# A change to a kernel

A Trainium2 kernel in raw Bass. Each change is traced through the code before it is run; then its result is given, and at the end why.

## The inputs

From the reference program:

~~~python
D_MODEL = 2048
BATCH = 1
SEQ = 256
DEPTH = 1
ATT_HEAD_DIM = 128
ATT_HEADS_PER_GROUP = 8
DILATION_GROUPS = ((128, 1), (512, 4), (2048, 16))
N_ATT_GROUPS = len(DILATION_GROUPS)
ATT_GROUP_WIDTH = ATT_HEADS_PER_GROUP * ATT_HEAD_DIM
ROPE_DIM = ATT_HEAD_DIM // 4
ROPE_THETA = 500000.0
ATT_BLOCK = 128
RET_HEADS = 8
RET_QK_DIM = D_MODEL // 16
RET_V_DIM = 2 * RET_QK_DIM
RET_CHUNK = 128
RET_ROT_BASE = 10000.0
N_EXPERT_GROUPS = 4
EXPERTS_PER_GROUP = 8
N_EXPERTS = N_EXPERT_GROUPS * EXPERTS_PER_GROUP
TOP_K = 2
EXPERT_HIDDEN = D_MODEL // 4
MOE_BLOCK = 128
ALPHA = (2.0 * DEPTH) ** 0.25
BETA = (8.0 * DEPTH) ** -0.25
LN_EPS = 1e-5
NEG_INF = -1e30
IN_SPLITS = (N_ATT_GROUPS * ATT_GROUP_WIDTH,) * 3 + (RET_HEADS * RET_QK_DIM,) * 2 + (RET_HEADS * RET_V_DIM,) * 2 + (D_MODEL,) * 2
IN_WIDTH = sum(IN_SPLITS)
kernel_name = "hybrid_dilated_attn_retention_hmoe_deepnorm"
_drawn_inputs = setup_inputs
def setup_inputs(seed: int = 0) -> dict:
    key = jax.random.key(seed)
    ks = jax.random.split(key, 17)
    f32 = jnp.float32
    L, D = DEPTH, D_MODEL
    nrm = lambda k, shape, scale: jax.random.normal(k, shape, f32) * scale
    return {
        "x": nrm(ks[0], (BATCH, SEQ, D), 1.0),
        "positions": jnp.broadcast_to(jnp.arange(SEQ, dtype=jnp.int32), (BATCH, SEQ)),
        "w_in": nrm(ks[1], (L, D, IN_WIDTH), D ** -0.5),
        "w_branch_attn": nrm(ks[2], (L, ATT_GROUP_WIDTH, D), ATT_GROUP_WIDTH ** -0.5),
        "w_branch_ret": nrm(ks[3], (L, RET_HEADS * RET_V_DIM, D), (RET_HEADS * RET_V_DIM) ** -0.5),
        "w_out": nrm(ks[4], (L, D, D), BETA * D ** -0.5),
        "ln1_scale": 1.0 + nrm(ks[5], (L, D), 0.02),
        "ln1_bias": nrm(ks[6], (L, D), 0.02),
        "w_group_router": nrm(ks[7], (L, D, N_EXPERT_GROUPS), D ** -0.5),
        "b_group_router": nrm(ks[8], (L, N_EXPERT_GROUPS), 0.01),
        "w_expert_router": nrm(ks[9], (L, N_EXPERT_GROUPS, D, EXPERTS_PER_GROUP), D ** -0.5),
        "b_expert_router": nrm(ks[10], (L, N_EXPERT_GROUPS, EXPERTS_PER_GROUP), 0.01),
        "w_expert_gate": nrm(ks[11], (L, N_EXPERTS, D, EXPERT_HIDDEN), D ** -0.5),
        "w_expert_up": nrm(ks[12], (L, N_EXPERTS, D, EXPERT_HIDDEN), D ** -0.5),
        "w_expert_down": nrm(ks[13], (L, N_EXPERTS, EXPERT_HIDDEN, D), BETA * EXPERT_HIDDEN ** -0.5),
        "ln2_scale": 1.0 + nrm(ks[14], (L, D), 0.02),
        "ln2_bias": nrm(ks[15], (L, D), 0.02),
    }
def setup_inputs(seed=0):
    import zlib
    import numpy as np
    out = dict(_drawn_inputs(seed))
    spreads = {}
    factors = {'b_group_router': 18.636, 'b_expert_router': 8.0, 'ln2_scale': 7.768, 'ln2_bias': 7.664}
    for name, (base, spread) in spreads.items():
        noise = np.random.default_rng([zlib.crc32(name.encode()), seed]).standard_normal(out[name].shape)
        drawn = base * np.exp(spread * noise) if base else spread * noise
        out[name] = __import__('jax').numpy.asarray(drawn.astype(out[name].dtype))
    for name, factor in factors.items():
        out[name] = (out[name] * factor).astype(out[name].dtype)
    return out
~~~

## The kernel

This version passes the check below. Parts that the changes do not touch are left out, as marked.

~~~python
import math
from contextlib import ExitStack
import numpy as np
import concourse.bass as bass
from concourse import mybir
F32 = mybir.dt.float32
F32R = mybir.dt.float32r
I32 = mybir.dt.int32
ALU = mybir.AluOpType
ACT = mybir.ActivationFunctionType
AX_X = mybir.AxisListType.X
P = 128
SEQ = 256
TOK = SEQ // P
D = 2048
KD = D // P
CH = 512
# ... lines 18 to 20 left out
HEADS = 8
HH = HEADS // 2
# ... lines 23 to 27 left out
NE, NGRP, EPG = 32, 4, 8
HID = 512
KH = HID // P
ROWS = 64
ASSIGN = SEQ * 2
MORE = ASSIGN // ROWS
ALPHA = 2.0 ** 0.25
# ... lines 35 to 65 left out
READ = {c: TPC * c + TPC - 1 + LAG for c in range(NC)}
# ... lines 67 to 89 left out
KQ = 8
UNITS = 6
GU = 4
KB2 = KH // (UNITS - GU)
QS = KD // KQ
# ... lines 95 to 98 left out
ROUTER_AT = (3, 4, 5, 6, 7, 8, 9)
WR_LOADS = 1 + NGRP + 2 * 2 + 2
Z_TURN = {10: 0, 18: 1, 26: 2}
Z_COPY = {n + 2: j for n, j in Z_TURN.items()}
# ... lines 103 to 109 stand in the diff
NI = ROT_A + ROT_R
C_FIRST = C_INV + NI
C_TRI = C_FIRST
C_QS = C_TRI + P
C_KS = C_QS + 2 * TOK * HH
C_MASK = C_KS + 2 * TOK * HH
C_END = C_MASK + KEYS
# ... lines 117 to 124 left out
def constants():
    t = np.arange(P)
    first = np.zeros((P, C_END), np.float32)
    col = C_MASK
    for tile in range(TOK):
        q = tile * P + t[:, None]
        k = np.arange((tile + 1) * P)[None, :]
        for window, dilation in GROUPS:
            ok = (k <= q) & (q - k <= window) & ((q - k) % dilation == 0)
            first[:, col:col + k.size] = np.where(ok, 0.0, NEG)
            col += k.size
    first[:, C_ID:C_ID + P] = np.eye(P)
    first[:, C_TRI:C_TRI + P] = t[:, None] <= t[None, :]
    inv_a = 500000.0 ** (-np.arange(0, 2 * ROT_A, 2) / (2 * ROT_A))
    inv_r = 10000.0 ** (-np.linspace(0.0, 1.0, ROT_R))
    first[:, C_INV:C_INV + NI] = np.concatenate([inv_a, inv_r])
# ... lines 141 to 158 left out
def build(nc, x, positions, w_in, w_branch_attn, w_branch_ret, w_out, ln1_scale, ln1_bias,
# ... lines 160 to 163 left out
    def at(name, kb, shape, dtype=F32):
        return nc.alloc_sbuf_tensor_at(name, [P, *shape], dtype, offset=base + int(kb * KB) // 32 * 32)
# ... lines 166 to 181 left out
    OT = at("OT", 156, [HEADS, SEQ])
    RT = at("RT", 164, [2 * HEADS, SEQ])
# ... lines 184 to 190 left out
    ON = at("ON", 203.2, [TOK, DH])
# ... lines 192 to 197 left out
    SUM = at("SUM", 206.8, [TOK])
    RS = at("RS", 206.85, [TOK])
    EPS = at("EPS", 207.75, [TOK])
    BST = at("BST", 206.9, [TOK, 6])
    MV = at("MV", 206.95, [TOK, 2])
# ... lines 203 to 212 left out
    RH = at("RH", 0, [2 * HEADS, SEQ], F32R)
    RL = at("RL", 16, [2 * HEADS, SEQ], F32R)
    OH = at("OH", 132, [HEADS, SEQ], F32R)
    OL = at("OL", 140, [HEADS, SEQ], F32R)
# ... lines 217 to 219 left out
    Z = at("Z", 180, [TOK, D])
    XC = at("XC", 176, [TOK, CH])
    W = at("W", 80, [UNITS, 8 * CH])
# ... lines 223 to 233 left out
    LSB = at("LSB", 202.05, [2, KD])
# ... lines 235 to 237 left out
    XG = at("XG", 60, [2 * CH])
# ... lines 239 to 242 left out
    NHF = at("NHF", 202.75, [TOK])
# ... lines 244 to 267 left out
    LATER = at("LATER", 57, [2, TOK, NE])
    AC = small("AC", [TOK, NE])
    CUM = small("CUM", [TOK, NE])
# ... lines 271 to 284 left out
    XE = at("XE", 32, [2, KD, ROWS])
# ... lines 286 to 288 left out
    HT = at("HT", 46, [KH, ROWS])
    YH = at("YH", 48, [2 * CH], F32R)
    YL = at("YL", 52, [2 * CH], F32R)
    S1B = at("S1B", 40, [D])
    B1B = at("B1B", 48, [D])
    S2B = at("S2B", 64, [D])
    B2B = at("B2B", 72, [D])
    DIAG = at("DIAG", 56, [2, 2 * TOK, P])
    HIT = at("HIT", 56, [2, SEQ])
    HITW = at("HITW", 58, [2, SEQ])
# ... lines 299 to 310 stand in the diff
    PST, PNS = 0, NE
    def sem(name):
        return ctx.enter_context(nc.semaphore(name))
    raw_landed = [sem(f"raw_landed{i}") for i in range(RING)]
    hi_done, lo_done, tile_used = sem("hi_done"), sem("lo_done"), sem("tile_used")
    sums_read = sem("sums_read")
    x_landed = [sem(f"x_landed{q}") for q in range(4)]
    warm_ready = sem("warm_ready")
    pos_landed, c_landed, m_landed = sem("pos_landed"), sem("c_landed"), sem("m_landed")
    x_turned, x_high, x_low, red_done, trig_done = (sem("x_turned"), sem("x_high"), sem("x_low"),
                                                    sem("red_done"), sem("trig_done"))
    nat_ready, rotated, g_used = sem("nat_ready"), sem("rotated"), sem("g_used")
    turned, turn_read = sem("turned"), sem("turn_read")
    scored, masked, exped = sem("scored"), sem("masked"), sem("exped")
    p_turned, pt_act, pt_dve, o_done, o_norm = (sem("p_turned"), sem("pt_act"), sem("pt_dve"),
                                                sem("o_done"), sem("o_norm"))
    r_scored, r_masked, r_done, r_stats, r_rstd, r_norm, r_turned, r_read = (
        sem("r_scored"), sem("r_masked"), sem("r_done"), sem("r_stats"), sem("r_rstd"),
        sem("r_norm"), sem("r_turned"), sem("r_read"))
    b_high, b_low, m_ready, m_turned, m_read = (sem("b_high"), sem("b_low"), sem("m_ready"),
                                                sem("m_turned"), sem("m_read"))
    y_read, xc_landed, z_done = sem("y_read"), sem("xc_landed"), sem("z_done")
    m_high, m_low = sem("m_high"), sem("m_low")
    rc_landed, wr_landed, ln_stats, ln_rstd, nmr_ready = (
        sem("rc_landed"), sem("wr_landed"), sem("ln_stats"), sem("ln_rstd"), sem("nmr_ready"))
    router_ready, cc_sums, cc_read, z3_done, zt_turned, zt_read, lg_sums = (
        sem("router_ready"), sem("cc_sums"), sem("cc_read"), sem("z3_done"), sem("zt_turned"), sem("zt_read"),
        sem("lg_sums"))
    z_norm = sem("z_norm")
    placed, diag_ready, row_sums, row_read = sem("placed"), sem("diag_ready"), sem("row_sums"), sem("row_read")
    g_max, g_exp, v_diff, v_exp, assigned, counted, val_ready, row_done, table_ready = (
        sem("g_max"), sem("g_exp"), sem("v_diff"), sem("v_exp"), sem("assigned"), sem("counted"),
        sem("val_ready"), sem("row_done"), sem("table_ready"))
    sel_ready, gathered, xg_stored, xe_turned, xe_stored = (sem("sel_ready"), sem("gathered"), sem("xg_stored"),
                                                            sem("xe_turned"), sem("xe_stored"))
    w_landed = [sem(f"w_landed{c}") for c in range(UNITS)]
    wodd_landed = [sem(f"wodd_landed{c}") for c in range(2)]
    gu_used, d_used, w_ready = sem("gu_used"), sem("d_used"), sem("w_ready")
    tanh_done, h_ready, h_turned, ht_ready = sem("tanh_done"), sem("h_ready"), sem("h_turned"), sem("ht_ready")
    y_act, y_dve, g_ready, spread, added = (sem("y_act"), sem("y_dve"), sem("g_ready"),
                                            sem("spread"), sem("added"))
# ... lines 352 to 357 stand in the diff
    w_a_k = w_branch_attn.rearrange("l (k p) n -> p (l k) n", p=P)
    w_r_k = w_branch_ret.rearrange("l (k p) n -> p (l k) n", p=P)
# ... lines 360 to 365 stand in the diff
    def load_tile(eng, tile, i, src):
        eng.wait_ge(lo_done, tile + 1)
        eng.dma_start(RAW[:, i % RING], src).then_inc(raw_landed[i % RING], 16)
    def split_high(act, tile, i, turn):
        act.wait_ge(raw_landed[i % RING], (turn + i // RING) * 16 + 16)
        act.wait_ge(tile_used, tile + 1)
        act.activation(WH[:, i % RING], RAW[:, i % RING], ACT.Copy).then_inc(hi_done, 1)
# ... lines 373 to 376 left out
    def multiply_tile(pe, tile, i, high, low, k0, bank, first, last):
        pe.wait_ge(lo_done, tile + RING + 1)
        for j in range(KT):
            for t in range(TOK):
                hs, ls = (s[:, k0 + j, t * P:(t + 1) * P] for s in (high, low))
                wh, wl = WH[:, i % RING, j], WL[:, i % RING, j]
                end = last and j == KT - 1
                pe.matmul(PS[:, bank + t], hs, wh, start=first and j == 0, stop=False)
                pe.matmul(PS[:, bank + t], hs, wl, start=False, stop=False)
# ... lines 386 to 391 stand in the diff
        def load_x(q):
            sp.dma_start(XN[:, :, q * CH:(q + 1) * CH], x_rows[:, :, q * CH:(q + 1) * CH]).then_inc(x_landed[q], 16)
        sp.sem_inc(lo_done, RING)
        sp.dma_start(CST[:, 0:C_FIRST], consts[:, 0:C_FIRST]).then_inc(c_landed, 16)
        for half in range(2):
            for c, (_, _, col, step) in enumerate(CHUNKS):
                for i in range(TPC):
                    load_tile(sp, half * TILES + c * TPC + i, i,
                              w_in_k[:, KT * i:KT * i + KT, half * step + col:half * step + col + CH])
                    if half == 0 and c == 0:
                        if i < 4:
                            load_x(i)
                        if i == 3:
                            sp.dma_start(POSI[:], positions.rearrange("b (t p) -> p (b t)", p=P),
                                         allow_slow_non_contiguous=True).then_inc(pos_landed, 16)
# ... lines 407 to 421 stand in the diff
                if not isinstance(item, int) or item > 1:
                    sp.wait_ge(gu_used, (item - 1) * GU + (c + 1))
                sp.dma_start(dst, w[:, bass.ds(expert, 1), 0, :].rearrange("p e n -> p (e n)")).then_inc(landed, 16)
        def load_second(item, expert):
            for c in (2, 3):
                load_slot(item, expert, c)
        def load_last_down(expert):
            sp.wait_ge(gu_used, (NE - 1) * GU + 2)
            for c in range(GU, UNITS):
# ... lines 431 to 439 stand in the diff
                sp.wait_ge(tile_used, T2 + RING)
                sp.dma_start(WSG[:].rearrange("p j (b g) -> p j b g", b=4),
                             w_group_router.rearrange("l (j p b) g -> p (l j) b g", p=P, b=4),
                             allow_slow_non_contiguous=True).then_inc(wr_landed, 16)
            elif m <= NGRP:
# ... lines 445 to 459 left out
        for n in range(BR):
# ... lines 461 to 464 left out
            if n in EARLY:
# ... lines 466 to 469 left out
                load_slot(0, 0, EARLY[n])
        for n in range(OUT):
# ... lines 472 to 479 left out
            if n == 11:
                sp.wait_ge(m_turned, 8)
                sp.dma_start(RC[:], route_consts).then_inc(rc_landed, 16)
# ... lines 483 to 489 stand in the diff
        load_first(1, 1, True)
        load_first(2, 2, False)
        load_second(1, 1)
        def load_pair(i):
            for n in range(2):
# ... lines 495 to 497 left out
                load_down(2 * i + (n + 1), (i + 1) * 2 if n else 2 * i + 1)
        with sp.Fori(0, NE // 2 - 2) as i:
# ... lines 500 to 502 left out
        sp.wait_ge(gu_used, NE * GU + 2)
        sp.dma_start(S2B[:], ln2_scale.broadcast_to((P, D))).then_inc(s2_landed, 16)
        sp.dma_start(B2B[:], ln2_bias.broadcast_to((P, D))).then_inc(s2_landed, 16)
        sp.wait_ge(table_ready, 1)
        n_more = sp.value_load(ITAB[0:1, MORE:MORE + 1], min_val=0, max_val=MORE)
        with sp.If(n_more > 0):
            with sp.Fori(0, MORE) as i:
                with sp.If(i < n_more):
                    sp.wait_ge(d_used, (NE + 1) * (UNITS - GU))
# ... lines 512 to 522 stand in the diff
        pe.sem_inc(gu_used, GU)
        pe.sem_inc(d_used, UNITS - GU)
        def keep_busy(bank, count, ones, zeros):
# ... lines 526 to 530 left out
        def turn_x(b):
# ... lines 532 to 535 left out
            for k in (2 * b, 2 * b + 1):
                for t in range(TOK):
                    c0 = (k % 2) * SEQ + t * P
                    mm = pe.transpose(PS[:, 2 + b % X_BANKS, c0:c0 + P], XN[:, t, k * P:(k + 1) * P], ident)
# ... lines 540 to 586 left out
        def ret_values(half, h):
# ... lines 588 to 591 left out
            for t in range(TOK):
                for k in range(t + 1):
                    c0 = t * P if k == 0 else SEQ
# ... lines 595 to 735 left out
        def gather(item):
            pe.wait_ge(sel_ready, item * TOK + TOK)
            for t in range(TOK):
                if isinstance(item, int) and item == 0:
                    pe.wait_ge(z_norm, t + 1)
                for n in range(2):
                    for m in range(2):
                        c0 = (2 * m + n) * CH
                        mm = pe.matmul(PS[m * ROWS:(m + 1) * ROWS, 2 + n], SEL[:, t], ZN[:, t, c0:c0 + CH],
                                       start=t == 0, stop=t == 1)
            mm.then_inc(gathered, 1)
        def turn_rows(item):
            pe.wait_ge(xg_stored, item + 1)
            for k in range(KQ):
                mm = pe.transpose(PS[:, 4 + k // 4, k % 4 * P:(k % 4 + 1) * P],
                                  XG[:].rearrange("p (c k) -> p k c", k=KQ)[:, k], rid)
            mm.then_inc(xe_turned, 1)
        def gate_up(item, q, rows, odd=False, more=False):
            pe.wait_ge(xe_stored, item * QS + (q + 1))
            for m in range(2):
                if q:
                    pe.wait_ge(w_landed[2 + m], item * 16 + 16)
                elif odd:
                    pe.wait_ge(wodd_landed[m], item * 8 + 8)
                else:
                    pe.wait_ge(w_landed[m], item * 16 - 14 * 16 if more else item * 8 + 16)
            for j in range(KQ):
                k = KQ * q + j
                for m in range(2):
                    w = WODD[m][:] if odd and q == 0 else W[:, 2 * q + m]
                    mm = pe.matmul(PS[m * ROWS:(m + 1) * ROWS, 0], rows[:, k, 0:ROWS],
                                   w[:, j * HID:(j + 1) * HID], start=k == 0, stop=k == KD - 1)
            mm.then_inc(gu_used, 2)
        def turn_hidden(item):
            for b in range(KH):
                mm = pe.transpose(PS[:, 1, b * ROWS:(b + 1) * ROWS],
                                  HB[0:ROWS].rearrange("p (c b) -> p b c", b=KH)[:, b],
                                  RC[0:ROWS, R_ID:R_ID + ROWS])
            mm.then_inc(h_turned, 1)
        def turn_hidden_more(item):
            pe.wait_ge(h_ready, item + 1)
            for b in range(KH):
                mm = pe.matmul(PS[:, 1, b * ROWS:(b + 1) * ROWS],
                               HB[0:ROWS].rearrange("p (c b) -> p b c", b=KH)[:, b],
                               RC[0:ROWS, R_ID:R_ID + ROWS], start=True, stop=True)
            mm.then_inc(h_turned, 1)
        def down(item, blocks, first=False, last=False, more=False):
            slot = 0 if last else GU
# ... lines 784 to 802 stand in the diff
                pe.wait_ge(added, item * 4 + (2 * t + n + 1))
                for part, y, ready in ((0, YH, y_act), (1, YL, y_dve)):
# ... lines 805 to 811 stand in the diff
        def take(item):
            return XE[:, item % 2]
        gather(0)
        keep_busy(0, 1, rid, RC[:, R_IOTA:R_IOTA + CH])
        turn_rows(0)
        keep_busy(0, 2, rid, RC[:, R_IOTA:R_IOTA + CH])
        gate_up(0, 0, take(0))
        gather(1)
        gate_up(0, 1, take(0))
        turn_rows(1)
        pe.wait_ge(h_ready, 1)
        gate_up(1, 0, take(1), odd=True)
        turn_hidden(0)
        gather(2)
# ... lines 826 to 829 left out
        gate_up(1, 1, take(1))
        pe.wait_ge(val_ready, 1)
        pe.wait_ge(row_read, 2)
        pe.matmul(PS[0:1, 6, 0:MORE], VAL[:, 0:1], rid[:, 0:MORE], start=True, stop=True)
        pe.matmul(PS[0:1, 6, MORE:MORE + 1], VAL[:, 1:2], rid[:, 0:1], start=True,
# ... lines 835 to 875 stand in the diff
    def _(act):
        act.sem_inc(tile_used, RING)
        act.sem_inc(sums_read, 1)
        act.sem_inc(turn_read, 1)
        def high_x(b):
            act.wait_ge(x_turned, b + 1)
            act.activation(XH[:, 2 * b:2 * b + 2].rearrange("p k n -> p (k n)"), PS[:, 2 + b % X_BANKS],
                           ACT.Copy).then_inc(x_high, 1)
        def read_chunk(half, c):
            kind, g, _, _ = CHUNKS[c]
            act.wait_ge(tile_used, half * TILES + TPC * (c + 1) + RING)
            src = PS[:, pair(half, c):pair(half, c) + 2]
            if c in NATS:
# ... lines 889 to 891 left out
                elif before:
                    act.wait_ge(g_used, half * len(GRS) + GRS.index(before[-1]) + 1)
                if kind == "gr":
                    act.activation(TH[:], src, ACT.Tanh, scale=0.5)
                act.activation(NAT[:], src, ACT.Copy).then_inc(nat_ready, 1)
            elif kind == "va":
                act.activation(VA[:, g], src, ACT.Copy).then_inc(sums_read, 1)
            elif kind == "vr":
                act.activation(VR[:, g], src, ACT.Copy).then_inc(sums_read, 1)
            else:
                dst = GT[:, half:half + 1, g // 2, :, (g % 2) * CH:(g % 2 + 1) * CH]
                act.activation(dst.rearrange("p o t n -> p (o t) n"), src, ACT.Tanh,
                               scale=0.5).then_inc(sums_read, 1)
        def read_turn(half, n, kind, a, t):
            act.wait_ge(turned, half * NT + n + 1)
            if kind == "head":
                dst = OT[:, half * HH + a:half * HH + a + 1].rearrange("p o n -> p (o n)")
                src = PS[:, TB, 0:SEQ]
            else:
# ... lines 911 to 913 left out
                src = PS[:, TB].rearrange("p (h n) -> p h n", h=HH)
            act.activation(dst, src, ACT.Copy).then_inc(turn_read, 1)
        def att_exp(half, h):
            act.wait_ge(masked, half * HH + h + 1)
            act.activation(SM[:, 0:NG * P], SM[:, 0:NG * P], ACT.Exp, bias=NM[:, 0:1],
                           accum_out=SUM[:, 0:1])
            act.activation(SM[:, NG * P:KEYS], SM[:, NG * P:KEYS], ACT.Exp, bias=NM[:, 1:2],
                           accum_out=SUM[:, 1:2]).then_inc(exped, 1)
        def att_pt(half, h):
            act.wait_ge(p_turned, half * HH + h + 1)
            act.activation(PT[:, NG * P:KEYS], PS[:, S1:S2 + 1].rearrange("p b n -> p (b n)")[:, 0:NG * SEQ],
                           ACT.Copy).then_inc(pt_act, 1)
        def ret_read(half, h):
            act.wait_ge(r_turned, half * HH + h + 1)
            act.activation(RT[:, half * 2 * HH + 2 * h:half * 2 * HH + 2 * h + 2].rearrange("p f n -> p (f n)"), PS[:, S2],
                           ACT.Copy).then_inc(r_read, 1)
        def branch_high(q):
            for k in (2 * q, 2 * q + 1):
                high, src = (OH[:, k], OT[:, k]) if k < HEADS else (RH[:, k - HEADS], RT[:, k - HEADS])
                act.activation(high, src, ACT.Copy).then_inc(b_high, 1)
# ... lines 934 to 962 left out
        def read_merged(j, t):
            act.wait_ge(m_turned, TOK * j + t + 1)
            act.activation(MT[:, 4 * j:4 * j + 4, t * P:(t + 1) * P],
                           PS[:, S0 + t].rearrange("p (b n) -> p b n", b=4),
                           ACT.Copy, scale=0.5).then_inc(m_read, 1)
        def merged_high(q):
            for k in (2 * q, 2 * q + 1):
                act.activation(MH[:, k], MT[:, k], ACT.Copy).then_inc(m_high, 1)
# ... lines 971 to 984 left out
        for n in range(OUT):
# ... lines 986 to 992 left out
            if n in Z_COPY:
# ... lines 994 to 996 left out
                for t in range(TOK):
                    act.activation(ZTJ[t][:], PS[:, 6 + t], ACT.Copy).then_inc(zt_read, 1)
        for t in range(TOK):
            act.wait_ge(zt_turned, 3 * TOK + t + 1)
            act.activation(ZT3[:, t], PS[:, 6 + t], ACT.Copy).then_inc(zt_read, 1)
        act.wait_ge(nmr_ready, 1)
        for t in range(TOK):
            act.activation(ZN[:, t], Z[:, t], ACT.Identity, bias=NMR[:, t:t + 1],
                           scale=RSTD1[:, t:t + 1]).then_inc(z_norm, 1)
# ... lines 1006 to 1009 left out
        def hidden_tanh(item):
            act.wait_ge(gu_used, item * GU + 2 * GU)
            if isinstance(item, int):
                act.wait_ge(scaled, 1)
            act.activation(TG[0:ROWS], PS[0:ROWS, 0], ACT.Tanh, scale=0.5).then_inc(tanh_done, 1)
        def rows_copy(item):
            act.wait_ge(gathered, item + 1)
            for n in range(2):
                last = act.activation(XG[:, n * CH:(n + 1) * CH], PS[:, 2 + n], ACT.Copy)
            last.then_inc(xg_stored, 1)
        def rows_scaled(item, buf):
            act.wait_ge(xe_turned, item + 1)
            for j in range(QS):
                for k in range(KQ):
                    c0, at_k = k % 4 * P + j * ROWS, KQ * j + k
                    last = act.activation(XE[:, buf, at_k], PS[:, 4 + k // 4, c0:c0 + ROWS], ACT.Identity,
                                          bias=LSB[:, 1, at_k:at_k + 1], scale=LSB[:, 0, at_k:at_k + 1])
                last.then_inc(xe_stored, 1)
        def hidden_copy(item):
# ... lines 1029 to 1042 stand in the diff
            hidden_tanh(item + 1)
            rows_scaled(item + 2, buf)
            y_high(item)
        rows_copy(0)
        rows_scaled(0, 0)
        rows_copy(1)
# ... lines 1049 to 1068 stand in the diff
        def angles(part):
            if part == 0:
                dve.wait_ge(c_landed, 16)
                dve.wait_ge(pos_landed, 16)
# ... lines 1073 to 1111 left out
        def rotate(half, c):
# ... lines 1113 to 1124 left out
            last = dve.tensor_tensor(nat[:, :, :, 0:2 * n], nat[:, :, :, 0:2 * n], tmp[:, :, :, 0:2 * n],
                                     ALU.add)
            if kind in ("qa", "ka"):
                last.then_inc(rotated, 1)
        def scale_heads(half, c):
            kind = CHUNKS[c][0]
            nat = NAT[:].rearrange("p t (h d) -> p t h d", h=HH)
            if kind in ("qr", "kr"):
                dve.drain()
                c0 = C_QS if kind == "qr" else C_KS
# ... lines 1135 to 1157 left out
        def att_norm(half, h):
            dve.wait_ge(o_done, half * HH + h + 1)
            for t in range(TOK):
                last = dve.tensor_scalar(ON[:, t], PS[:, S0, t * P:(t + 1) * P], RS[:, t:t + 1], None, ALU.mult)
            last.then_inc(o_norm, 1)
        def ret_mask(half, h):
# ... lines 1164 to 1167 left out
            dve.tensor_tensor(ST[:, SEQ:SEQ + P], PS[:, S0, SEQ:SEQ + P], tri, ALU.mult).then_inc(r_masked, 1)
        def ret_norm(half, h):
# ... lines 1170 to 1173 left out
            for t in range(TOK):
                last = dve.bn_aggr(MV[:, t], BST[:, t])
            last.then_inc(r_stats, 1)
# ... lines 1177 to 1184 left out
        def branch_low(q):
            for k in (2 * q, 2 * q + 1):
                dve.wait_ge(b_high, k + 1)
                low, src, high = ((OL[:, k], OT[:, k], OH[:, k]) if k < HEADS else
                                  (RL[:, k - HEADS], RT[:, k - HEADS], RH[:, k - HEADS]))
                dve.tensor_tensor(low, src, high.bitcast(F32), ALU.subtract).then_inc(b_low, 1)
# ... lines 1191 to 1302 left out
        for t in range(TOK):
            last = dve.bn_aggr(MV1[:, t], BS1[:, t].rearrange("p j s -> p (j s)"))
# ... lines 1305 to 1352 left out
        for t in range(TOK):
            last = dve.tensor_tensor(CUM[:, t], LATER[:, 0, 0], LATER[:, 0, 1], ALU.add)
        last.then_inc(assigned, 1)
# ... lines 1356 to 1372 left out
        def select_next(item):
            dve.drain()
            dve.wait_ge(gathered, item)
            dve.tensor_scalar(YD[:], YD[:], -float(ROWS), None, ALU.add)
            dve.drain()
            select(YD)
# ... lines 1379 to 1425 left out
        for t in range(TOK):
            last = dve.scalar_tensor_tensor(Z[:, t], B1B[:], ALPHA, Z[:, t], ALU.mult, ALU.add)
        last.then_inc(scaled, 1)
# ... lines 1429 to 1441 left out
        for f, v in enumerate((YPOS, WT)):
            for n in range(2):
                for t in range(TOK):
                    last = dve.tensor_scalar(DIAG[:, f, TOK * n + t], ident, v[:, n, t:t + 1], None, ALU.mult)
        last.then_inc(diag_ready, 1)
# ... lines 1447 to 1454 left out
        dve.tensor_reduce(VAL[:, 0:1], PB[:], AX_X, ALU.add)
        dve.drain()
        dve.tensor_reduce(VAL[:, 1:2], NOV[:], AX_X, ALU.add).then_inc(val_ready, 1)
        select_next(2)
        def hidden(item):
            dve.wait_ge(tanh_done, item + 1)
            dve.scalar_tensor_tensor(SG[0:ROWS], TG[0:ROWS], 1.0, PS[0:ROWS, 0], ALU.add, ALU.mult)
# ... lines 1462 to 1468 stand in the diff
            dve.tensor_scalar(HIT[:].rearrange("p n t -> p (n t)"), YPR[:], PBASE[:, 0:1], None, ALU.is_equal)
            dve.drain()
# ... lines 1471 to 1484 stand in the diff
            for n in range(2):
# ... lines 1486 to 1497 stand in the diff
            dve.wait_ge(row_sums, f + 1)
            dve.tensor_copy(rows[:], PS[:, 6 + f]).then_inc(row_read, 1)
        select_next(3)
        dve.wait_ge(row_done, 1)
        dve.tensor_copy(ITAB[0:1, 0:MORE + 1], PS[0:1, 6, 0:MORE + 1]).then_inc(table_ready, 1)
        dve.tensor_scalar(PBASE[:], RC[:, R_ROW:R_ROW + 1], float(-ROWS), None, ALU.add)
# ... lines 1504 to 1510 stand in the diff
            hidden(i + 2)
# ... lines 1512 to 1552 stand in the diff
        pool.drain()
        def rstd(var, tmp, dst, half_neg, wait, value, done):
            pool.wait_ge(wait, value)
            pool.tensor_tensor(tmp, var, EPS[:, 0:tmp.shape[1]], ALU.add)
            pool.drain()
            pool.tensor_tensor(dst, tmp, half_neg, ALU.pow).then_inc(done, 1)
        for half in range(2):
            for h in range(HH):
                rstd(MV[:, :, 1], VE[:], RSTD[:], HALFN[:], r_stats, half * HH + h + 1, r_rstd)
        rstd(MV1[:, :, 1], VE1[:], RSTD1[:], NHF[:], ln_stats, 1, ln_rstd)
# ... lines 1563 to 1571 stand in the diff
        "w_expert_up", "w_expert_down", "ln2_scale", "ln2_bias"]
def kernel(**inputs):
    import numpy as _np
# ... lines 1575 to 1579 left out
    first, route = constants()
    both = [(n, _np.ascontiguousarray(inputs[n])) for n in _INS] + [("first", first), ("route", route)]
# ... lines 1582 to 1584 left out
    args.append(nc.dram_tensor("out_dram", (1, SEQ, D), _mybir.dt.float32, kind="ExternalOutput").ap())
# ... lines 1586 to 1588 left out
~~~

## The check

Each version is built for the chip and then run in the instruction-level simulator with its race detector on. The run must end, and the outputs must be finite and agree with the reference within bounds. A version can fail by a data race, a semaphore race, a deadlock, NaN or inf, wrong values, a read of memory that it has not written, or a refusal by the build. The simulator fills memory that was never written with NaN and refuses most reads of bytes that still belong to an earlier tile.

## Change 1, to the kernel above

~~~diff
--- before.py
+++ after.py
@@ -103,7 +103,8 @@
 Z_LOGIT = {n + 4: j for n, j in Z_TURN.items()}
 CC_AT = 16
 FILL, FILL_PLACES = 7, 1
-LATE = {10: 1, 13: 3, 16: 4, 19: 5}
+LATE = {10: 1, 13: 3, 17: 4}
+PIECES = [(0, 0, 2 * CH), (0, 2 * CH, 2 * CH)] + [(1, j * CH, CH) for j in range(4)]
 KEYS = NG * P + NG * SEQ
 C_ID = 0
 C_INV = C_ID + P
@@ -299,12 +300,16 @@
     GS = at("GS", 47, [SEQ], F32R)
     YPR = at("YPR", 176, [2 * SEQ])
     WTR = at("WTR", 178, [2 * SEQ])
-    BS2 = at("BS2", 199.75, [TOK, 4, 6])
+    BS2 = at("BS2", 199.75, [4, 6])
     MV2 = at("MV2", 200, [TOK, 2])
     VE2 = at("VE2", 200.1, [TOK])
     RSTD2 = at("RSTD2", 200.2, [TOK])
     PBASE = at("PBASE", 200.3, [1])
     WROW = at("WROW", 200.4, [1])
+    WROWL = at("WROWL", 200.44, [1])
+    GSL = at("GSL", 60, [SEQ], F32R)
+    JUNK = at("JUNK", 32, [D])
+    SUMS = at("SUMS", 201.6, [3])
     PS = ctx.enter_context(nc.psum_tensor("PS", [P, 8, CH], F32))
     S0, S1, S2, TB = 4, 5, 6, 7
     PL = 2 * P
@@ -352,6 +357,7 @@
     s1_landed, s2_landed, scaled, c_stats, c_rstd, rows_done, stored = (
         sem("s1_landed"), sem("s2_landed"), sem("scaled"), sem("c_stats"), sem("c_rstd"),
         sem("rows_done"), sem("stored"))
+    a_steps, a_stats, z_more = sem("a_steps"), sem("a_stats"), sem("z_more")
     x_rows = x.rearrange("b (t p) d -> p (b t) d", p=P)
     out_rows = out.rearrange("b (t p) d -> p (b t) d", p=P)
     w_in_k = w_in.rearrange("l (k p) n -> p (l k) n", p=P)
@@ -360,6 +366,7 @@
     w_o_k = w_out.rearrange("l (k p) n -> p (l k) n", p=P)
     gate_w = w_expert_gate.rearrange("l e (j p k) h -> p (l e) j (k h)", p=P, k=KQ)
     up_w = w_expert_up.rearrange("l e (j p k) h -> p (l e) j (k h)", p=P, k=KQ)
+    whole_down = w_expert_down.rearrange("l e (p k) d -> p (l e) (k d)", p=P)
     down_w = w_expert_down.rearrange("l e (p u b) d -> p (l e) u (b d)", u=UNITS - GU, b=KB2)
     def turn_index(kind, a, t=0):
         return next(n for n, (_, kd, b, u) in enumerate(TURNS) if (kd, b, u) == (kind, a, t))
@@ -386,6 +393,8 @@
                 mm = pe.matmul(PS[:, bank + t], ls, wh, start=False, stop=end)
         mm.then_inc(tile_used, 1)
         return mm
+    def y_bank(last):
+        return 0 if last else 2
     block = ctx.enter_context(nc.Block())
     @block.sync
     def _(sp):
@@ -407,15 +416,14 @@
                         if i == 5:
                             sp.dma_start(CST[:, C_FIRST:C_END], consts[:, C_FIRST:C_END]).then_inc(m_landed, 16)
         def load_slot(item, expert, c):
-            if c < GU:
-                sp.wait_ge(gu_used, item * GU + c + 1)
-                src = (gate_w, up_w)[c % 2]
-                sp.dma_start(W[:, c], src[:, bass.ds(expert, 1), c // 2, :]
-                             .rearrange("p e n -> p (e n)")).then_inc(w_landed[c], 16)
-            else:
-                sp.wait_ge(d_used, item * (UNITS - GU) + c - GU + 1)
-                sp.dma_start(W[:, c], down_w[:, bass.ds(expert, 1), c - GU, :]
-                             .rearrange("p e d -> p (e d)")).then_inc(w_landed[c], 16)
+            sp.wait_ge(gu_used, item * GU + c + 1)
+            src = (gate_w, up_w)[c % 2]
+            sp.dma_start(W[:, c], src[:, bass.ds(expert, 1), c // 2, :]
+                         .rearrange("p e n -> p (e n)")).then_inc(w_landed[c], 16)
+        def load_down(item, expert):
+            sp.wait_ge(d_used, item * (UNITS - GU) + UNITS - GU)
+            sp.dma_start(W[:, GU:UNITS].rearrange("p u n -> p (u n)"), whole_down[:, bass.ds(expert, 1), :]
+                         .rearrange("p e d -> p (e d)")).then_inc(w_landed[GU], 16)
         def load_first(item, expert, odd):
             for c, w in enumerate((gate_w, up_w)):
                 dst, landed = (WODD[c][:], wodd_landed[c]) if odd else (W[:, c], w_landed[c])
@@ -431,9 +439,6 @@
                 sp.dma_start(W[:, c - GU], down_w[:, expert, c - GU, :]).then_inc(w_landed[c - GU], 16)
         def load_gate_up(item, expert):
             for c in range(GU):
-                load_slot(item, expert, c)
-        def load_down(item, expert):
-            for c in range(GU, UNITS):
                 load_slot(item, expert, c)
         def load_router(m):
             if m == 0:
@@ -483,7 +488,10 @@
             if n in LATE:
                 if n == 10:
                     sp.wait_ge(y_read, 8)
-                load_slot(0, 0, LATE[n])
+                if LATE[n] < GU:
+                    load_slot(0, 0, LATE[n])
+                else:
+                    load_down(0, 0)
         sp.wait_ge(tile_used, T4 + RING)
         sp.dma_start(S1B[:], ln1_scale.broadcast_to((P, D))).then_inc(s1_landed, 16)
         sp.dma_start(B1B[:], ln1_bias.broadcast_to((P, D))).then_inc(s1_landed, 16)
@@ -512,11 +520,10 @@
                     expert = sp.value_load(ITAB[0:1, bass.ds(i, 1)], min_val=0, max_val=NE - 1)
                     load_gate_up(i + NE, expert)
                     load_down(i + NE, expert)
-        for n in range(2 * TOK):
+        for n, (t, c0, width) in enumerate(PIECES):
             sp.wait_ge(rows_done, n + 1)
-            t, c0 = n // 2, (n % 2) * 2 * CH
-            sp.dma_start(out_rows[:, t, c0:c0 + 2 * CH], Z[:, t, c0:c0 + 2 * CH]).then_inc(stored, 16)
-        sp.wait_ge(stored, 16 * 2 * TOK)
+            sp.dma_start(out_rows[:, t, c0:c0 + width], Z[:, t, c0:c0 + width]).then_inc(stored, 16)
+        sp.wait_ge(stored, 16 * len(PIECES))
     @block.tensor
     def _(pe):
         ident = CST[:, C_ID:C_ID + P]
@@ -784,19 +791,21 @@
             for b in blocks:
                 if b == 0:
                     pe.wait_ge(ht_ready, item + 1)
-                    if not first:
+                    if not first and not last:
                         pe.wait_ge(y_dve, item * 2)
-                if b % KB2 == 0:
-                    pe.wait_ge(w_landed[slot + b // KB2], (NE // 2 + 1) * 16 if last else item * 16 + (0 if more else 16))
+                if last and b % KB2 == 0:
+                    pe.wait_ge(w_landed[b // KB2], (NE // 2 + 1) * 16)
+                elif not last and b == 0:
+                    pe.wait_ge(w_landed[GU], item * 16 + (0 if more else 16))
                 for n in range(2):
                     for m in range(2):
                         col = (b % KB2) * D + (2 * m + n) * CH
-                        mm = pe.matmul(PS[m * ROWS:(m + 1) * ROWS, 2 + n], HT[:, b],
+                        mm = pe.matmul(PS[m * ROWS:(m + 1) * ROWS, y_bank(last) + n], HT[:, b],
                                        W[:, slot + b // KB2, col:col + CH], start=b == 0,
                                        stop=b == KH - 1)
                 if b % KB2 == KB2 - 1:
                     mm.then_inc(d_used, 1)
-        def spread_rows(item, t):
+        def spread_rows(item, t, gs=GS):
             if t == 0:
                 pe.wait_ge(g_ready, item + 1)
             for n in range(2):
@@ -805,7 +814,7 @@
                     if t == 0:
                         pe.wait_ge(ready, item * 2 + (n + 1))
                     for m in range(2):
-                        mm = pe.matmul(PS[:, 4 + 2 * n + m], GS[m * ROWS:(m + 1) * ROWS, t * P:(t + 1) * P],
+                        mm = pe.matmul(PS[:, 4 + 2 * n + m], gs[m * ROWS:(m + 1) * ROWS, t * P:(t + 1) * P],
                                        y[m * ROWS:(m + 1) * ROWS, n * CH:(n + 1) * CH],
                                        start=part == 0, stop=part == 1)
                 mm.then_inc(spread, 1)
@@ -835,41 +844,50 @@
                   stop=True).then_inc(row_done, 1)
         turn_rows(2)
         down(0, range(KH), first=True)
-        with pe.Fori(0, (NE - 2) // 2) as pair_i:
-            for odd in range(2):
-                i = 2 * pair_i + odd
-                pe.wait_ge(h_ready, i + 2)
-                gate_up(i + 2, 0, take(odd), odd=odd == 1)
-                turn_hidden(i + 1)
-                spread_rows(i, 0)
-                gather(i + 3)
-                gate_up(i + 2, 1, take(odd))
-                pe.wait_ge(added, i * 4 + 3)
-                turn_rows(i + 3)
-                down(i + 1, range(KH))
-                pe.wait_ge(xe_stored, (i + 4) * QS)
-                spread_rows(i, 1)
+        def ahead(i, odd):
+            pe.wait_ge(h_ready, i + 2)
+            gate_up(i + 2, 0, take(odd), odd=odd == 1)
+            turn_hidden(i + 1)
+            spread_rows(i, 0)
+            gather(i + 3)
+            gate_up(i + 2, 1, take(odd))
+            pe.wait_ge(added, i * 4 + 3)
+            turn_rows(i + 3)
+            down(i + 1, range(KH))
+            pe.wait_ge(xe_stored, (i + 4) * QS)
+            spread_rows(i, 1)
+        with pe.Fori(0, NE // 2 - 2) as pair_i:
+            ahead(2 * pair_i, 0)
+            ahead(2 * pair_i + 1, 1)
+        ahead(NE - 4, 0)
+        pe.wait_ge(h_ready, NE - 1)
+        gate_up(NE - 1, 0, take(1), odd=True)
+        turn_hidden(NE - 2)
+        spread_rows(NE - 3, 0)
+        gate_up(NE - 1, 1, take(1))
+        down(NE - 2, range(KH))
         pe.wait_ge(h_ready, NE)
         turn_hidden(NE - 1)
+        spread_rows(NE - 3, 1)
         down(NE - 1, (0, 1), last=True)
         spread_rows(NE - 2, 0)
         down(NE - 1, (2,), last=True)
         spread_rows(NE - 2, 1)
         down(NE - 1, (3,), last=True)
         for t in range(TOK):
-            spread_rows(NE - 1, t)
+            spread_rows(NE - 1, t, GSL)
         n_more = pe.value_load(ITAB[0:1, MORE:MORE + 1], min_val=0, max_val=MORE)
         with pe.If(n_more > 0):
             with pe.Fori(0, MORE) as i:
                 with pe.If(i < n_more):
+                    pe.wait_ge(y_dve, (i + NE) * 2)
+                    gather(i + NE)
+                    pe.wait_ge(added, (i + NE) * 4 + 2)
+                    turn_rows(i + NE)
                     for q in range(QS):
                         gate_up(i + NE, q, take(0), more=True)
                     turn_hidden_more(i + NE)
-                    gather(i + (NE + 1))
-                    pe.wait_ge(added, (i + NE) * 4 + 2)
-                    turn_rows(i + (NE + 1))
                     down(i + NE, range(KH), more=True)
-                    pe.wait_ge(xe_stored, (i + (NE + 2)) * QS)
                     for t in range(TOK):
                         spread_rows(i + NE, t)
     @block.scalar
@@ -1029,14 +1047,14 @@
             act.wait_ge(h_turned, item + 1)
             act.activation(HT[:].rearrange("p b n -> p (b n)"), PS[:, 1, 0:KH * ROWS],
                            ACT.Copy).then_inc(ht_ready, 1)
-        def y_high(item):
+        def y_high(item, last=False):
             act.wait_ge(d_used, (item + 2) * (UNITS - GU))
             act.wait_ge(w_ready, item + 1)
             if not isinstance(item, int) or item:
                 act.wait_ge(spread, item * 4)
             for n in range(2):
-                act.activation(YH[:, n * CH:(n + 1) * CH], PS[:, 2 + n], ACT.Copy,
-                               scale=WROW[:, 0:1]).then_inc(y_act, 1)
+                act.activation(YH[:, n * CH:(n + 1) * CH], PS[:, y_bank(last) + n], ACT.Copy,
+                               scale=(WROWL if last else WROW)[:, 0:1]).then_inc(y_act, 1)
         def ahead(item, buf):
             hidden_copy(item)
             rows_copy(item + 2)
@@ -1049,20 +1067,38 @@
         hidden_tanh(0)
         rows_scaled(1, 1)
         ahead(0, 0)
-        with act.Fori(0, NE // 2 - 1) as i:
+        with act.Fori(0, NE // 2 - 2) as i:
             ahead(2 * i + 1, 1)
             ahead(2 * i + 2, 0)
+        ahead(NE - 3, 1)
+        hidden_copy(NE - 2)
+        hidden_tanh(NE - 1)
         hidden_copy(NE - 1)
-        y_high(NE - 1)
+        y_high(NE - 2)
+        y_high(NE - 1, last=True)
+        def second_stats(run):
+            act.activation(JUNK[:], Z[:, 1], ACT.Copy, accum_out=SUMS[:, 0:1]).then_inc(a_steps, 1)
+            act.wait_ge(a_steps, 3 * run + 1)
+            act.activation(SUMS[:, 1:2], SUMS[:, 0:1], ACT.Copy, scale=-1.0 / D)
+            act.activation(MV2[:, 1, 0:1], SUMS[:, 0:1], ACT.Copy, scale=1.0 / D).then_inc(a_steps, 1)
+            act.wait_ge(a_steps, 3 * run + 2)
+            act.activation(JUNK[:], Z[:, 1], ACT.Square, bias=SUMS[:, 1:2],
+                           accum_out=SUMS[:, 2:3]).then_inc(a_steps, 1)
+            act.wait_ge(a_steps, 3 * run + 3)
+            act.activation(MV2[:, 1, 1:2], SUMS[:, 2:3], ACT.Copy, scale=1.0 / D).then_inc(a_stats, 1)
+        act.wait_ge(added, NE * 4 + 2)
+        second_stats(0)
         n_more = act.value_load(ITAB[0:1, MORE:MORE + 1], min_val=0, max_val=MORE)
         with act.If(n_more > 0):
             with act.Fori(0, MORE) as i:
                 with act.If(i < n_more):
+                    rows_copy(i + NE)
+                    rows_scaled(i + NE, 0)
                     hidden_tanh(i + NE)
                     hidden_copy(i + NE)
-                    rows_copy(i + (NE + 1))
-                    rows_scaled(i + (NE + 1), 0)
                     y_high(i + NE)
+            act.wait_ge(z_more, 1)
+            second_stats(1)
     @block.vector
     def _(dve):
         dve.memset(SM[:, 0:P + CH], 0.0).then_inc(warm_ready, 1)
@@ -1462,7 +1498,7 @@
             dve.drain()
             dve.scalar_tensor_tensor(HB[0:ROWS], SG[0:ROWS], 0.5, PS[ROWS:2 * ROWS, 0], ALU.mult,
                                      ALU.mult).then_inc(h_ready, 1)
-        def row_weights(item):
+        def row_weights(item, wrow=WROW):
             dve.drain()
             dve.tensor_scalar(PBASE[:], PBASE[:], float(ROWS), None, ALU.add)
             dve.drain()
@@ -1471,14 +1507,15 @@
             dve.tensor_tensor(HITW[:].rearrange("p n t -> p (n t)"), HIT[:].rearrange("p n t -> p (n t)"),
                               WTR[:], ALU.mult)
             dve.drain()
-            dve.tensor_reduce(WROW[:], HITW[:].rearrange("p n t -> p (n t)"), AX_X, ALU.add).then_inc(w_ready, 1)
-        def row_tokens(item):
-            dve.drain()
-            dve.tensor_tensor(GS[:], HIT[:, 0], HIT[:, 1], ALU.add).then_inc(g_ready, 1)
-        def y_low(item):
+            dve.tensor_reduce(wrow[:], HITW[:].rearrange("p n t -> p (n t)"), AX_X, ALU.add).then_inc(w_ready, 1)
+        def row_tokens(item, gs=GS):
+            dve.drain()
+            dve.tensor_tensor(gs[:], HIT[:, 0], HIT[:, 1], ALU.add).then_inc(g_ready, 1)
+        def y_low(item, last=False):
             for n in range(2):
                 dve.wait_ge(y_act, item * 2 + (n + 1))
-                dve.scalar_tensor_tensor(YL[:, n * CH:(n + 1) * CH], PS[:, 2 + n], WROW[:, 0:1],
+                dve.scalar_tensor_tensor(YL[:, n * CH:(n + 1) * CH], PS[:, y_bank(last) + n],
+                                         (WROWL if last else WROW)[:, 0:1],
                                          YH[:, n * CH:(n + 1) * CH].bitcast(F32), ALU.mult,
                                          ALU.subtract).then_inc(y_dve, 1)
         def add_rows(item, t):
@@ -1486,12 +1523,12 @@
                 dve.wait_ge(spread, item * 4 + (2 * t + n + 1))
                 z = Z[:, t].rearrange("p (m n c) -> p n m c", m=2, n=2)[:, n]
                 dve.tensor_tensor(z, PS[:, 4 + 2 * n:6 + 2 * n], z, ALU.add).then_inc(added, 1)
-        def row_stats(t):
+        def first_stats():
             dve.drain()
             for j in range(4):
-                dve.bn_stats(BS2[:, t, j], Z[:, t, j * CH:(j + 1) * CH])
-            dve.drain()
-            dve.bn_aggr(MV2[:, t], BS2[:, t].rearrange("p j s -> p (j s)")).then_inc(c_stats, 1)
+                dve.bn_stats(BS2[:, j], Z[:, 0, j * CH:(j + 1) * CH])
+            dve.drain()
+            dve.bn_aggr(MV2[:, 0], BS2[:].rearrange("p j s -> p (j s)")).then_inc(c_stats, 1)
         dve.sem_inc(added, 2)
         hidden(0)
         for f, rows in enumerate((YPR, WTR)):
@@ -1504,7 +1541,7 @@
         hidden(1)
         row_weights(0)
         row_tokens(0)
-        with dve.Fori(0, NE - 2) as i:
+        with dve.Fori(0, NE - 4) as i:
             y_low(i)
             add_rows(i, 0)
             select_next(i + 4)
@@ -1512,41 +1549,52 @@
             row_weights(i + 1)
             add_rows(i, 1)
             row_tokens(i + 1)
+        for i in (NE - 4, NE - 3):
+            y_low(i)
+            add_rows(i, 0)
+            hidden(i + 2)
+            row_weights(i + 1)
+            add_rows(i, 1)
+            row_tokens(i + 1)
+        row_weights(NE - 1, WROWL)
+        row_tokens(NE - 1, GSL)
         y_low(NE - 2)
-        add_rows(NE - 2, 0)
-        row_weights(NE - 1)
-        add_rows(NE - 2, 1)
-        row_tokens(NE - 1)
-        y_low(NE - 1)
+        for t in range(TOK):
+            add_rows(NE - 2, t)
+        y_low(NE - 1, last=True)
         for t in range(TOK):
             add_rows(NE - 1, t)
-            row_stats(t)
+        first_stats()
         n_more = dve.value_load(ITAB[0:1, MORE:MORE + 1], min_val=0, max_val=MORE)
         with dve.If(n_more > 0):
             with dve.Fori(0, MORE) as i:
                 with dve.If(i < n_more):
+                    select_next(i + NE)
                     hidden(i + NE)
                     row_weights(i + NE)
                     row_tokens(i + NE)
-                    select_next(i + (NE + 2))
                     y_low(i + NE)
                     for t in range(TOK):
                         add_rows(i + NE, t)
-            for t in range(TOK):
-                row_stats(t)
+            dve.drain()
+            dve.sem_inc(z_more, 1)
+            first_stats()
+            dve.wait_ge(a_stats, 2)
         dve.wait_ge(s2_landed, 32)
         for t in range(TOK):
+            if t:
+                dve.wait_ge(a_stats, 1)
             for h in range(2):
                 cols = slice(h * 2 * CH, (h + 1) * 2 * CH)
                 dve.scalar_tensor_tensor(Z[:, t, cols], Z[:, t, cols], MV2[:, t, 0:1], S2B[:, cols],
                                          ALU.subtract, ALU.mult)
             dve.drain()
-            if t == 0:
-                dve.wait_ge(c_rstd, 2)
-            for h in range(2):
-                cols = slice(h * 2 * CH, (h + 1) * 2 * CH)
-                dve.scalar_tensor_tensor(Z[:, t, cols], Z[:, t, cols], RSTD2[:, t:t + 1], B2B[:, cols],
-                                         ALU.mult, ALU.add).then_inc(rows_done, 1)
+            dve.wait_ge(c_rstd, t + 1)
+            for tile, c0, width in PIECES:
+                if tile == t:
+                    cols = slice(c0, c0 + width)
+                    dve.scalar_tensor_tensor(Z[:, t, cols], Z[:, t, cols], RSTD2[:, t:t + 1], B2B[:, cols],
+                                             ALU.mult, ALU.add).then_inc(rows_done, 1)
     @block.gpsimd
     def _(pool):
         pool.memset(EPS[:], LN_EPS)
@@ -1563,9 +1611,10 @@
         pool.wait_ge(table_ready, 1)
         n_more = pool.value_load(ITAB[0:1, MORE:MORE + 1], min_val=0, max_val=MORE)
         with pool.If(n_more > 0):
-            pool.wait_ge(c_stats, 2 * TOK)
-        for t in range(TOK):
-            rstd(MV2[:, t:t + 1, 1], VE2[:, t:t + 1], RSTD2[:, t:t + 1], NHF[:, t:t + 1], c_stats, t + 1, c_rstd)
+            pool.wait_ge(c_stats, 2)
+            pool.wait_ge(a_stats, 2)
+        for t in range(TOK):
+            rstd(MV2[:, t:t + 1, 1], VE2[:, t:t + 1], RSTD2[:, t:t + 1], NHF[:, t:t + 1], (c_stats, a_stats)[t], 1, c_rstd)
     ctx.close()
 _INS = ["x", "positions", "w_in", "w_branch_attn", "w_branch_ret", "w_out", "ln1_scale", "ln1_bias",
         "w_group_router", "b_group_router", "w_expert_router", "b_expert_router", "w_expert_gate",
~~~

### Trace

**Step 1. Hunks.**
- `LATE` ends `17: 4`; `PIECES` is new.
- `BS2` shrinks. `WROWL`, `GSL` (60 KB), `JUNK` (32 KB) and `SUMS` (201.6 KB) are new.
- Semaphores `a_steps`, `a_stats`, `z_more`; view `whole_down`; `y_bank`.
- SP: `load_down` becomes one DMA into slots 4 and 5 on `w_landed[GU]`; stores follow `PIECES`.
- PE: the last `down` uses banks 0 and 1; the tail is unrolled; overflow gathers move.
- ACT: tail unrolled, `second_stats` added, overflow reordered.
- DVE: `select_next` stops at 31; `WROWL`/`GSL` for item 31; stats for tile 0 only.
- Pool: waits on `c_stats` or `a_stats` per tile.

**Step 2. Weight load.** Does one DMA put the bytes where two did? The old view was `(p u b) d`, with u=2, b=2, and row p*4+u*2+b. The new `(p k) d` has row p*4+k. Slot 4 holds 4096 elements, which is k=0,1, and slot 5 holds k=2,3. `down` reads `W[:, slot + b // KB2]` at column `(b % KB2) * D`: the same rows.

Item 30 waits `d_used` ≥ 62. The initial 2 plus downs 0..29 (60) gives 62, so both slots are free. `down(30)` waits `w_landed[GU]` ≥ 496, that is 31 loads, items 0..30. Overflow item 32 waits 512: those 31 plus one. Each load follows the previous use, so two loads never share the semaphore in flight, the hazard the Trainium skill's DMA page warns of. `load_last_down` still lands in slots 0 and 1 on their own semaphores.

**Step 3. Earlier load of slot 5.** Could 160–176 KB still be in use at n=17, where the old load came at 19? `OT` and `RT` lie there; the printed guard is `sp.wait_ge(y_read, 8)` at n=10. Other tenants of that span are left out. Nothing printed shows one live then.

**Step 4. PE tail.** The loop runs `pair_i` 0..13, items 0..27, then `ahead(28, 0)`. At i=28 it gathers 31; DVE's `Fori` ends at i=27 with `select_next(31)`, so `sel_ready` reaches 64 as needed. `turn_rows(31)` waits `added` ≥ 115: 2+112+1, met by the first half of `add_rows(28, 0)`, which frees banks 4 and 5.

The wait `xe_stored` ≥ 64 is met by ACT's `ahead(29, 1)`, which does `rows_scaled(31, 1)`; its loop covers 1..28. Buffer 1 matches `take(1)`.

Then `h_ready` ≥ 31 comes from `hidden(30)` at DVE i=28. `spread_rows(29, 0)` needs `g_ready` 30 and `added` ≥ 117, given in the same trip, then y of 29. ACT's `y_high(29)` needs `d_used` 62, `w_ready` 30, `spread` 116; all precede it. `down(30)` waits `y_dve` ≥ 60, met by `y_low(29)`.

**Step 5. Can the three engines cycle at the end?** DVE i=29 does `hidden(31)` before `add_rows(29, 1)`. It needs `tanh_done` 32. ACT gives that after `hidden_copy(30)`, needing `h_turned` 31, which PE issues before `spread_rows(29, 0)`. PE then waits `h_ready` 32, turns item 31, and issues `spread_rows(29, 1)` with `added` ≥ 119 already met by `add_rows(29, 0)`. ACT's `hidden_copy(31)` comes before `y_high(30)` and depends only on that turn. `y_high(30)` needs `d_used` 64, `w_ready` 31, `spread` 120. No circle forms.

**Step 6. Banks 0 and 1.** Does `down(31)` overwrite live data? Bank 0 held gate/up of 31: `tanh_done` 32 precedes DVE's read, and `pe.wait_ge(h_ready, NE)` follows both. Bank 1 held the turned hidden rows, released by `pe.wait_ge(ht_ready, item + 1)`. Blocks 0,1 / 2 / 3 are split by spreads into banks 4–7, so the accumulation bits of banks 0 and 1 survive. The dropped `y_dve` wait protected banks 2 and 3, which this call no longer writes. `y_high(31)` waits `d_used` 66, the full count.

**Step 7. `WROWL` and `GSL`.** `row_weights(31, WROWL)` runs before y of 30 uses `WROW`; the separate buffer keeps that weight. `WROW` starts at byte 205184 and `WROWL` at 205248, so they are disjoint. `PBASE` steps once per item, in order. `GSL` lies over `XG` (60–64 KB). Its write follows `hidden(31)`, hence `gate_up(31)`, hence `xe_stored` 64, hence `turn_rows(31)`: `XG` is dead. `GSL` is `F32R` like `GS`, written by the same DVE add. `g_ready` 32 gates its reader. `YL` of 31 is written after `add_rows(30, 1)` has met spread 124; `YH` waits 124 too.

**Step 8. `second_stats`.** `JUNK` covers 32–40 KB, exactly `XE`. It starts at `added` ≥ 130 = 2+128, all adds complete, long after `gate_up(31)`. Reading `Z[:, 1]` is ordered by that wait. Each dependent ACT step waits `a_steps` 1, 2, 3, and in run 1 4, 5, 6. The `SUMS[:, 1:2]` write has no increment of its own, but the next ACT instruction has; the Trainium skill's PSUM page gives ScalarE a strict FIFO queue. `SUMS[:, 2:3]` is read after step 3.

Is the arithmetic right? Bias −mean, Square, summed, over D: the population variance, as bn_aggr gives; the mean goes to column 0. Per the ScalarE tables page, the accumulator output adds along the free dimension; `att_exp` reuses its sums without a clear. A column vector [P,1] in SBUF is legal as bias of `Square`. `SUMS` is at byte 206432, 12 bytes, below `LSB` near 206880; its closer neighbours are left out.

**Step 9. Final rows.** Tile 0: `c_stats` 1, Pool, `c_rstd` 1. DVE writes `Z[:, 0]`, which ACT never reads in `second_stats`. Tile 1: `dve.wait_ge(a_stats, 1)` precedes the first in-place write, so ACT's reads are finished. `c_rstd` ≥ 2 follows. `PIECES` gives two stores of 1024 columns, then four of 512, in `rows_done` order 1..6; the end waits 96.

**Step 10. Overflow.** `select_next(32)` waits `gathered` 32, then `sel_ready` 66 frees `gather(32)`, which follows `y_dve` ≥ 64, so banks 0–3 are all read. Its `rows_copy` overwrites `GSL` only after the spreads of 31, earlier on PE in program order. `rows_scaled(32, 0)` overwrites `JUNK` after ACT's own `a_steps` 3 wait. `add_rows(32)` needs `y_high(32)`, after run 0 finished reading `Z`. Run 1 waits `z_more`, set after a drain; DVE and Pool wait `a_stats` 2, Pool also `c_stats` 2. The counts close.

**Step 11. Weighing.** No printed line yields a fault. Riskiest is the last `down` into banks 0 and 1 without `y_dve`, closed by `pe.wait_ge(h_ready, NE)` and the `ht_ready` wait. Remaining doubt rests on unseen tenants around `SUMS`, `WROWL` and slot 5 at n=17. The forecast is that the version passes.

Verdict before the run: it passes the check (chance of passing: 83 in 100).

### Result

The version failed with a data race.

~~~text
RaceCondition: Single-core race (core 0)
READ(MV2_179) without proper synchronization with prior op WRITE(MV2_179) which is DVE instruction #1398, but this READ is only synchronized with DVE instructions through #1397.
Prior Instruction I-11434 : DVE BNStatsAggregate out=[dt.float32@MV2_179_set:[[4, 128], [1, 2]]] in=[dt.float32@BS2_178_set:[[24, 128], [1, 24]]]  update:S[c_stats]++1
Current Instruction I-11525 : DVE TensorScalarPtr wait:S[s2_landed]>=32 out=[dt.float32@Z_100_set:[[4096, 128], [1, 1024]]] in=[dt.float32@Z_100_set:[[4096, 128], [1, 1024]], dt.float32@MV2_179_set:[[4, 128], [1, 1]], dt.float32@S2B_170_set:[[2048, 128], [1, 1024]]] op0=AluOpType.subtract reverse0=False op1=AluOpType.mult reverse1=False apply_transpose=False is_tensor_scalar_addr=False is_scalar_tensor_tensor=True is_tensor_tensor_scan=False negate_second_output=False 
~~~

## Trying a fix

The message names a read of `MV2` by the first `TensorScalarPtr`, which waits only for `s2_landed` ≥ 32. It is ordered behind DVE instructions through #1397, while `BNStatsAggregate`, #1398, wrote the mean. Formerly `row_stats(1)` opened with a drain after tile 0's `bn_aggr`, and tile 1's mean was read only after `c_rstd` ≥ 2. The change keeps only `first_stats()`, so its `bn_aggr` is the last DVE write before that read; `c_rstd` is waited for one operation too late. DVE queue order does not complete the write. The taken overflow branch has the same slip: its `first_stats()` is followed only by `a_stats`, which ACT raises. A repair must complete `bn_aggr` before the subtraction. One drain after the branch serves both paths.

~~~diff
--- before.py
+++ after.py
@@ -1581,4 +1581,5 @@
             first_stats()
             dve.wait_ge(a_stats, 2)
+        dve.drain()
         dve.wait_ge(s2_landed, 32)
         for t in range(TOK):
~~~

The drain completes `bn_aggr` on either path before `MV2[:, 0, 0:1]` is read. Tile 1's mean comes from ACT and stays behind `a_stats` ≥ 1. No semaphore count or buffer changes, and the drain waits for DVE work alone, so it cannot form a circle. What remains is a fault hidden behind this one, in the final rows or in left-out tenants near `SUMS`; the counts of `c_rstd` and `rows_done` close, so passing is likely. Chance of passing: 90 in 100.

The patched version passed the check.

The run confirms that the added `dve.drain()` cures the reported race and that no second fault shows in the run; the patched version was not run on a chip. By the code the drain covers the overflow path too. The patch takes back nothing of the change and gives up only overlap: earlier DVE work must finish before the final rows start. A wait on `c_stats` at this place could serve too, with a count of 1, or of 2 where the overflow branch was taken.

## Why change 1 failed

The deciding rule is that a DVE read of what an earlier DVE instruction wrote needs a wait or an explicit drain between the two; on the Trainium skill's VectorE page a same-engine read-after-write with neither a semaphore nor an intervening DVE operation is unsafe, and a `[P,1]` statistic used as the next operation's scalar was measured stale on trn2.

Before the change, the drains in `row_stats(1)` protected the tile 0 mean, and the drain and `c_rstd` wait of the t=0 pass protected tile 1's. A chip is exposed to the same hazard; whether the sequencer work between would hide it is not run.

The trace in hindsight. Step 9 failed. It recorded "Tile 0: `c_stats` 1, Pool, `c_rstd` 1. DVE writes `Z[:, 0]`, which ACT never reads" and so followed only `Z` and the reciprocal deviation, not the mean. Listing the DVE instructions from `first_stats()` to the first use of `MV2[:, t, 0:1]` would have shown the missing drain. Asking what the second `row_stats` call had supplied would have shown the loss.

Step 10's "The counts close" has the same gap on the overflow path. Step 11's "No printed line yields a fault" is wrong, since the write, the waits and the read are all printed in the diff. Step 8 leaned on ScalarE's FIFO queue for `SUMS[:, 1:2]`; the page gives queue order there, not completion order. The wait that covers it is the one on `a_steps`, raised by the next ACT instruction, and the patched version passed with that place unchanged. The deciding counts of steps 2, 4 and 6 hold.

To carry over. When a change removes a call that contains drains, list what lies between the remaining write and its first read on that engine, and check that a drain or a wait that follows from that write stands there. A wait on another engine's increment orders it only where that increment itself comes after a wait that covers the write, as `c_rstd` does through `c_stats`; `s2_landed` and `a_stats` do not.
